# A change to a kernel

A Trainium2 kernel in Tile for eight cores. Each change is traced through the code before it is run; then its result is given, and at the end why.

## The inputs

From the reference program:

~~~python
D_MODEL = 1024
BATCH = 1
SEQ = 1024
DEPTH = 1
CHUNK = 64
POOL_WIDTH = 512
POOL_WINDOWS = (2, 4, 8, 16)
POOL_GROUPS = len(POOL_WINDOWS)
POOL_GROUP_DIM = POOL_WIDTH // POOL_GROUPS
HEAD_DIM = 64
N_Q_HEADS = 8
N_KV_HEADS = 2
GQA_GROUP = N_Q_HEADS // N_KV_HEADS
WINDOW = 128
WINDOW_CHUNKS = WINDOW // CHUNK
ROPE_THETA = 500000.0
ROT_DIM = HEAD_DIM // 4
Q_WIDTH = N_Q_HEADS * HEAD_DIM
KV_WIDTH = N_KV_HEADS * HEAD_DIM
IN_WIDTH = POOL_WIDTH + Q_WIDTH + 2 * KV_WIDTH + 2 * D_MODEL
SPLITS = (POOL_WIDTH,
          POOL_WIDTH + Q_WIDTH,
          POOL_WIDTH + Q_WIDTH + KV_WIDTH,
          POOL_WIDTH + Q_WIDTH + 2 * KV_WIDTH,
          POOL_WIDTH + Q_WIDTH + 2 * KV_WIDTH + D_MODEL)
PEER_HEADS = 8
PEER_QDIM = 256
PEER_HALF = PEER_QDIM // 2
N_KEYS = 128
N_EXPERTS = N_KEYS * N_KEYS
PEER_TOPK = 16
PEER_BLOCK = 128
EPS = 1e-6
kernel_name = "chunk_causal_pool_swa_peer_hybrid"
_drawn_inputs = setup_float32
def setup_float32(seed: int = 0) -> dict:
    key = jax.random.key(0)
    ks = jax.random.split(key, 17)
    f32 = jnp.float32
    n = lambda k, shape: jax.random.normal(k, shape, f32)
    return {
        "x": n(ks[0], (BATCH, SEQ, D_MODEL)),
        "g_mix": 1.0 + 0.02 * n(ks[1], (DEPTH, D_MODEL)),
        "w_in": n(ks[2], (DEPTH, D_MODEL, IN_WIDTH)) * D_MODEL ** -0.5,
        "w_pool_grp": n(ks[3], (DEPTH, POOL_GROUPS, POOL_GROUP_DIM, POOL_GROUP_DIM)) * POOL_GROUP_DIM ** -0.5,
        "pool_scale": 1.0 + 0.02 * n(ks[4], (DEPTH, POOL_WIDTH)),
        "attn_sinks": 0.5 * n(ks[5], (DEPTH, N_Q_HEADS)),
        "w_branch_pool": n(ks[6], (DEPTH, POOL_WIDTH, D_MODEL)) * POOL_WIDTH ** -0.5,
        "w_branch_attn": n(ks[7], (DEPTH, Q_WIDTH, D_MODEL)) * Q_WIDTH ** -0.5,
        "w_out": n(ks[8], (DEPTH, D_MODEL, D_MODEL)) * D_MODEL ** -0.5,
        "g_ffn": 1.0 + 0.02 * n(ks[9], (DEPTH, D_MODEL)),
        "w_peer_q": n(ks[10], (DEPTH, D_MODEL, PEER_HEADS * PEER_QDIM)) * D_MODEL ** -0.5,
        "peer_keys_1": n(ks[11], (DEPTH, N_KEYS, PEER_HALF)) * PEER_HALF ** -0.5,
        "peer_keys_2": n(ks[12], (DEPTH, N_KEYS, PEER_HALF)) * PEER_HALF ** -0.5,
        "expert_down": n(ks[13], (DEPTH, N_EXPERTS, D_MODEL)) * D_MODEL ** -0.5,
        "expert_up": n(ks[14], (DEPTH, N_EXPERTS, D_MODEL)) * PEER_HEADS ** -0.5,
        "g_final": 1.0 + 0.02 * n(ks[15], (D_MODEL,)),
    }
def setup_float32(seed=0):
    import zlib
    import numpy as np
    out = dict(_drawn_inputs(seed))
    spreads = {}
    factors = {'g_mix': 2.83, 'pool_scale': 9.47, 'attn_sinks': 64.0, 'g_final': 23.536, 'g_ffn': 22.391}
    for name, (base, spread) in spreads.items():
        noise = np.random.default_rng([zlib.crc32(name.encode()), seed]).standard_normal(out[name].shape)
        drawn = base * np.exp(spread * noise) if base else spread * noise
        out[name] = __import__('jax').numpy.asarray(drawn.astype(out[name].dtype))
    for name, factor in factors.items():
        out[name] = (out[name] * factor).astype(out[name].dtype)
    return out
def setup_inputs():
    return {k: jnp.asarray(v).astype(jnp.bfloat16) for k, v in setup_float32(0).items()}
~~~

## The kernel

This version passes the check below. Parts that the changes do not touch are left out, as marked.

~~~python
import numpy as np
import ml_dtypes
import concourse.bass as bass
import concourse.tile as tile
from concourse import mybir
BF = mybir.dt.bfloat16
F32 = mybir.dt.float32
I32 = mybir.dt.int32
ACTF = mybir.ActivationFunctionType
ALU = mybir.AluOpType
AX = mybir.AxisListType
CORES = ("core_a", "core_b", "hbm")
GROUPS = [list(range(8))]
CAND = [(0, 1, 16), (1, 2, 8), (2, 3, 5), (3, 4, 4), (4, 5, 3), (5, 8, 2), (8, 16, 1)]
NCAND = sum((a1 - a0) * nb for a0, a1, nb in CAND)
def input_shard_spec():
    return {
        "expert_down": (None, CORES, None),
        "expert_up": (None, CORES, None),
        "w_peer_q": (None, None, CORES),
    }
def _tables():
# ... lines 23 to 46 left out
    sel = np.zeros((128, 2, 32), np.float32)
# ... lines 48 to 59 left out
class _Mem:
    def __init__(self, pool, ranges):
        self.pool = pool
        self.free = [[a * 1024, b * 1024] for a, b in ranges]
    def tile(self, shape, dtype, name, at=None):
        n = int(np.prod(shape[1:])) * (2 if dtype == BF else 4)
        n = (n + 31) // 32 * 32
        if at is None:
            for r in self.free:
                if r[1] - r[0] >= n:
                    off = r[0]
                    r[0] += n
                    break
            else:
                raise ValueError(f"no room for {name}: {n}")
        else:
            off = int(at * 1024)
        return self.pool.tile(shape, dtype, name=name, offset=off)
def kernel(tc, ins, outs):
# ... lines 79 to 91 left out
    sy, ve, sc, pe, gp = nc.sync, nc.vector, nc.scalar, nc.tensor, nc.gpsimd
# ... lines 93 to 98 left out
    with ExitStack() as top:
        cp = top.enter_context(tc.tile_pool(name="const", bufs=1))
        def load(t, src, eng=sy):
            eng.dma_start(out=t, in_=src)
        tps = top.enter_context(tc.tile_pool(name="tps", bufs=2, space=bass.MemoryType.PSUM))
        ps = pps = top.enter_context(tc.tile_pool(name="ps", bufs=3, space=bass.MemoryType.PSUM))
        pb = top.enter_context(tc.tile_pool(name="pb", bufs=3, space=bass.MemoryType.PSUM))
        mp = top.enter_context(tc.tile_pool(name="mem", bufs=1))
        pp = _Mem(mp, [(132, 160)])
        pl = _Mem(mp, [(116, 132), (160, 188)])
        x_own = cp.tile([128, 1024], BF, name="x_own")
        x_win = pp.tile([128, 1024], BF, name="x_win")
        w_qkv = pp.tile([128, 8, 768], BF, name="w_qkv", at=64)
        idb = cp.tile([128, 128], BF, name="idb")
# ... lines 113 to 120 left out
        rope_o = pp.tile([128, 32], F32, name="rope_o")
        rope_w = pp.tile([64, 32], F32, name="rope_w")
        vecs = pp.tile([12, 128], BF, name="vecs")
        load(vecs[0:8], ins["g_mix"][0].rearrange("(k p) -> k p", p=128), gp)
        load(vecs[8:12], ins["pool_scale"][0].rearrange("(k p) -> k p", p=128), gp)
        g_ffn = pl.tile([128, 1024], BF, name="g_ffn")
        ones = cp.tile([1, 128], BF, name="ones")
        load(g_ffn[0:1], ins["g_ffn"][0:1, :], gp)
        gp.memset(ones[:], 1.0)
        sk_all = pp.tile([128, 8], BF, name="sk_all")
# ... lines 131 to 133 left out
        maskr = pp.tile([128, 64], BF, name="maskr")
        load(maskr[:], mask_d[bass.ds(pid, 1), :].to_broadcast((128, 64)))
        w_p = pp.tile([128, 8, 512], BF, name="w_p", at=76)
        for k2 in range(4):
            load(w_p[:, 2 * k2:2 * k2 + 2], w_in[:, 2 * k2:2 * k2 + 2, 0:512])
        w_gp = pp.tile([128, 8, 1024], BF, name="w_gp", at=32)
        load(w_gp[:, :, 0:512], w_in[:, :, 1280:1792])
        w_grp = pl.tile([128, 4, 128], BF, name="w_grp")
        band = pl.tile([128, 4, 128], BF, name="band")
        bandh = pl.tile([128, 4, 128], BF, name="bandh")
# ... lines 144 to 148 left out
        w_ga = pp.tile([128, 8, 1024], BF, name="w_ga", at=48)
        load(w_ga[:, :, 0:512], w_in[:, :, 2304:2816])
        load(w_ga[:, :, 512:1024], w_in[:, :, 2816:3328])
        w_bp = pp.tile([128, 4, 1024], BF, name="w_bp", at=84)
        w_ba = pp.tile([128, 4, 1024], BF, name="w_ba", at=92)
        wba = ins["w_branch_attn"][0].rearrange("(g j d) n -> g d j n", g=2, j=4)
        for hf in range(2):
# ... lines 156 to 159 left out
        w_out = pp.tile([128, 8, 1024], BF, name="w_out", at=100)
# ... lines 161 to 163 left out
        kb = cp.tile([128, 2, 128], BF, name="kb")
        load(kb[:, 0], ins["peer_keys_1"][0])
        load(kb[:, 1], ins["peer_keys_2"][0])
        wq = pp.tile([128, 8, 256], BF, name="wq", at=0)
        load(wq[:], ins["w_peer_q"][0].rearrange("(p k) n -> p k n", k=8))
        D = [pp.tile([128, 4, 1024], BF, name=f"D{q}", at=32 + 8 * q) for q in range(4)]
        def load_d(q, qa=range(4)):
            dq = ins["expert_down"][0][512 * q:512 * q + 512].rearrange("(g i) n -> i g n", i=32)
            for a in qa:
                load(D[q][32 * a:32 * a + 32].rearrange("p b (g n) -> p (b g) n", n=256), dq[:, :, 256 * a:256 * a + 256])
        load_d(0)
        load_d(1, range(1))
        cslot = cp.tile([128, NCAND], I32, name="cslot")
        sinkt = pp.tile([128, 2, 2, 2], BF, name="sinkt")
        for j2 in range(2):
            rw = slice(64 * j2, 64 * j2 + 64)
            for c in range(2):
                gp.tensor_copy(sinkt[rw, :, c], sk_all[rw].rearrange("p (g jp j2) -> p j2 g jp", g=2, jp=2)[:, j2])
        iota_k = cp.tile([128, 128], I32, name="iota_k")
        gp.iota(iota_k[:], pattern=[[1, 128]], base=0, channel_multiplier=0)
        iota_e = cp.tile([128, 128, 16], BF, name="iota_e")
        gp.tensor_copy(iota_e[:], iota_k[:].unsqueeze(2).to_broadcast((128, 128, 16)))
        nhalf = cp.tile([128, 2], F32, name="nhalf")
        gp.memset(nhalf[:], -0.5)
        wu = cp.tile([128, 256], BF, name="wu")
        ve.memset(wu[:], 0.0)
        def warm(n):
            wu_ps = pb.tile([128, 256], F32, name="wu_ps", tag="pb")
            for _ in range(n):
                pe.matmul(wu_ps[:], lhsT=wu[:, 0:128], rhs=wu[:], start=True, stop=True)
        top.enter_context(tc.manual_schedule(engines={mybir.EngineType.PE}))
        warm(21)
        def rstd(r, ss, p0=0, ss2=None):
            ve.tensor_scalar(out=r, in0=ss, scalar1=1e-6 if ss2 is None else ss2, scalar2=None if ss2 is None else 1e-6,
                             op0=ALU.add, op1=ALU.bypass if ss2 is None else ALU.add)
            gp.tensor_tensor(out=r, in0=r, in1=nhalf[p0:p0 + r.shape[0], 0:r.shape[1]], op=ALU.pow)
        def rstd_sc(r, ss, base):
            sc.activation(r, ss, ACTF.Sqrt, bias=base)
            ve.reciprocal(r, r)
        def mean_sq(junk, x, acc):
            sc.activation(junk, x, ACTF.Square, scale=1.0 / 32, accum_out=acc)
        junk = pl.tile([128, 1024], F32, name="junk")
        hT = pp.tile([128, 8, 192], BF, name="hT")
        gT = pp.tile([128, 12], F32, name="gT")
        tpv = tps.tile([128, 8, 128], BF, name="tp", tag="tp")
# ... lines 209 to 211 left out
        for hf in range(2):
            ks = slice(4 * hf, 4 * hf + 4)
            tp1 = tps.tile([128, 8, 128], BF, name="tp", tag="tp")
# ... lines 215 to 219 left out
        tp2 = tps.tile([128, 8, 128], BF, name="tp", tag="tp")
        for k in range(8):
            pe.transpose(tp2[:, k, 0:64], x_win[0:64, 128 * k:128 * k + 128], idb[0:64, 0:64])
        ve.tensor_tensor(out=hT[:, :, 0:64], in0=tp2[:, :, 0:64],
                         in1=gT[:, 0:8].unsqueeze(2).to_broadcast((128, 8, 64)), op=ALU.mult)
        ssx = pp.tile([128, 2], F32, name="ssx")
        r2 = pp.tile([128, 2], F32, name="r2")
# ... lines 227 to 229 left out
        rh = pp.tile([128, 1], F32, name="rh")
        ve.tensor_scalar(out=rh[:], in0=r2[:, 0:1], scalar1=0.5, scalar2=None, op0=ALU.mult)
        r_o, r_w = r2[:, 0:1], r2[:, 1:2]
        def mm8(ps, lo, hi, w, c0, c1):
            for k in range(8):
                pe.matmul(ps, lhsT=hT[:, k, lo:hi], rhs=w[:, k, c0:c1], start=(k == 0), stop=(k == 7))
        q_ps = pps.tile([128, 512], F32, name="q_ps", tag="ps")
        kv_ps = pps.tile([128, 512], F32, name="kv_ps", tag="ps")
        kvw_ps = pps.tile([128, 512], F32, name="kvw_ps", tag="ps")
# ... lines 239 to 243 left out
        q_sb = pp.tile([128, 4, 2, 64], BF, name="q_sb")
        k_sb = pp.tile([128, 2, 64], BF, name="k_sb")
        kw_sb = pp.tile([64, 2, 64], BF, name="kw_sb")
        v_own = pp.tile([128, 128], BF, name="v_own")
        v_win = pp.tile([128, 128], BF, name="v_win")
        def rope(ps, nh, n, tab, r, tag):
            a = pl.tile([n, nh, 16], F32, name="ra_" + tag)
            b = pl.tile([n, nh, 16], F32, name="rb_" + tag)
            bc = lambda lo, hi: tab[:, lo:hi].unsqueeze(1).to_broadcast((n, nh, hi - lo))
            for o, i, lo, hi in ((a[:], ps[:, :, 0:16], 0, 16), (b[:, :, 0:8], ps[:, :, 8:16], 16, 24),
                                 (b[:, :, 8:16], ps[:, :, 0:8], 24, 32)):
                ve.scalar_tensor_tensor(out=o, in0=i, scalar=r, in1=bc(lo, hi), op0=ALU.mult, op1=ALU.mult)
            return a, b
# ... lines 257 to 266 left out
        ve.tensor_tensor(out=k_sb[:, :, 0:16], in0=a[:], in1=b[:], op=ALU.add)
        sc.mul(kw_sb[:, :, 16:64], kvw[:, :, 16:64], r_w[0:64])
        a, b = rope(kvw, 2, 64, rope_w[:], r_w[0:64], "kw")
        ve.tensor_tensor(out=kw_sb[:, :, 0:16], in0=a[:], in1=b[:], op=ALU.add)
        sc.mul(v_own[:], kv_ps[:, 128:256], r_o)
        sc.mul(v_win[:], kvw_ps[:, 128:256], r_w)
        pw_ps = pb.tile([128, 512], F32, name="pw_ps", tag="pb")
        p_ps = pb.tile([128, 512], F32, name="p_ps", tag="pb")
        def pool_mm(ks):
            for k in ks:
                pe.matmul(pw_ps[:], lhsT=hT[:, k, 0:128], rhs=w_p[:, k], start=(k == 0), stop=(k == 7))
                pe.matmul(p_ps[:], lhsT=hT[:, k, 64:192], rhs=w_p[:, k], start=(k == 0), stop=(k == 7))
        ths = {}
        def gate(nm, hf, w):
            g_ps = pps.tile([128, 512], F32, name="g_ps", tag="ps")
            mm8(g_ps[:], 64, 192, w, 512 * hf, 512 * hf + 512)
            th = ths[nm, hf] = pl.tile([128, 512], F32, name=f"th_{nm}{hf}")
            return lambda: sc.activation(th[:], g_ps[:], ACTF.Tanh, scale=rh[:])
        pool_mm(range(8))
        qT = pp.tile([128, 2, 4, 64], BF, name="qT")
        kT = pp.tile([128, 192], BF, name="kT")
        tp3 = tps.tile([128, 8, 128], BF, name="tp", tag="tp")
# ... lines 289 to 292 left out
        p_hi = pp.tile([128, 512], BF, name="p_hi")
        p_lo = pp.tile([128, 512], BF, name="p_lo")
        pw_hi = pp.tile([128, 512], BF, name="pw_hi")
        pw_lo = pp.tile([128, 512], BF, name="pw_lo")
# ... lines 297 to 301 left out
        ve.scalar_tensor_tensor(out=p_lo[:], in0=p_ps[:], scalar=r_o, in1=p_hi[:], op0=ALU.mult, op1=ALU.subtract)
        ve.scalar_tensor_tensor(out=pw_lo[:], in0=pw_ps[:], scalar=r_w, in1=pw_hi[:], op0=ALU.mult,
                                op1=ALU.subtract)
        gate("gp", 0, w_gp)()
        exps = pp.tile([128, 8, 128], BF, name="exps")
        mx = pp.tile([128, 8], F32, name="mx")
        negm = pp.tile([128, 8], F32, name="negm")
        rs = pp.tile([128, 8], F32, name="rs")
        es = pp.tile([128, 8], F32, name="es")
        rinv = pp.tile([128, 8], F32, name="rinv")
        PT = pp.tile([128, 8, 128], BF, name="PT")
# ... lines 313 to 315 left out
        for g in range(2):
            h4 = slice(4 * g, 4 * g + 4)
            s_ps = pps.tile([128, 2, 2, 128], F32, name="s_ps", tag="ps")
# ... lines 319 to 330 left out
        def expo(g):
            h4 = slice(4 * g, 4 * g + 4)
            for bk in range(4 * g, 4 * g + 4):
                sc.activation(exps[:, bk], s_pss[g][:, bk // 2 % 2, bk % 2], ACTF.Exp, bias=negm[:, bk:bk + 1],
                              scale=0.125, accum_out=rs[:, bk:bk + 1])
            sc.activation(es[:, h4], es[:, h4], ACTF.Exp)
        def norm(g):
            h4 = slice(4 * g, 4 * g + 4)
            ve.tensor_tensor(out=rs[:, h4], in0=rs[:, h4], in1=es[:, h4], op=ALU.add)
            ve.reciprocal(rinv[:, h4], rs[:, h4])
            ve.tensor_tensor(out=exps[:, h4], in0=exps[:, h4], in1=rinv[:, h4].unsqueeze(2).to_broadcast((128, 4, 128)),
                             op=ALU.mult)
        pl_ps = pb.tile([128, 4, 128], F32, name="pl_ps", tag="pb")
# ... lines 344 to 349 left out
        pl_hi = pp.tile([128, 4, 128], BF, name="pl_hi")
        pl_lo = pp.tile([128, 4, 128], BF, name="pl_lo")
        sc.copy(pl_hi[:], pl_ps[:])
        ve.tensor_tensor(out=pl_lo[:], in0=pl_ps[:], in1=pl_hi[:], op=ALU.subtract)
        gb_pss = []
        for hf in range(2):
            gb_pss.append(pb.tile([128, 512], F32, name="gb_ps", tag="pb"))
# ... lines 357 to 359 left out
        yg_ps = pb.tile([128, 4, 128], F32, name="yg_ps", tag="pb")
# ... lines 361 to 363 left out
        yg = pp.tile([128, 4, 128], F32, name="yg")
        yg_hi = pp.tile([128, 4, 128], BF, name="yg_hi")
        yg_lo = pp.tile([128, 4, 128], BF, name="yg_lo")
        expo(1)
        norm(0)
        ve.tensor_tensor(out=yg[:], in0=yg_ps[:], in1=psc.unsqueeze(2).to_broadcast((128, 4, 128)), op=ALU.mult)
# ... lines 370 to 372 left out
        ve.tensor_tensor(out=yg_lo[:], in0=yg[:], in1=yg_hi[:], op=ALU.subtract)
        for hf in range(2):
            sc.copy(g_ffn[:, 512 * hf:512 * hf + 512], gb_pss[hf][:])
        gate("ga", 0, w_ga)()
        tp4 = tps.tile([128, 8, 128], BF, name="tp", tag="tp")
# ... lines 378 to 381 left out
        a_ps = pb.tile([128, 4, 128], F32, name="a_ps", tag="pb")
# ... lines 383 to 389 left out
        aT = pp.tile([128, 4, 128], BF, name="aT")
        ve.tensor_copy(aT[:], a_ps[:])
        m_sb = pl.tile([128, 1024], BF, name="m_sb")
        mT = pl.tile([128, 8, 128], BF, name="mT")
        def branch(hf, lhs, w):
            ps_ = pb.tile([128, 512], F32, name="br_ps", tag="pb")
            n = 0
            for g in range(4):
                for l in lhs:
                    pe.matmul(ps_[:], lhsT=l[:, g], rhs=w[:, g, 512 * hf:512 * hf + 512], start=(n == 0),
                              stop=(n == 4 * len(lhs) - 1))
                    n += 1
            return ps_
        def gated(nm, hf, y_ps):
            th = ths[nm, hf]
            ve.scalar_tensor_tensor(out=th[:], in0=th[:], scalar=1.0, in1=y_ps[:], op0=ALU.add, op1=ALU.mult)
        def merge(hf):
            cs = slice(512 * hf, 512 * hf + 512)
            ve.tensor_tensor(out=m_sb[:, cs], in0=ths["gp", hf][:], in1=ths["ga", hf][:], op=ALU.add)
        def merge_t(hf):
            tp5 = tps.tile([128, 8, 128], BF, name="tp", tag="tp")
            ks = slice(4 * hf, 4 * hf + 4)
            for k in range(4 * hf, 4 * hf + 4):
                pe.transpose(tp5[:, k], m_sb[:, 128 * k:128 * k + 128], idb[:])
            if hf == 0:
                sc.mul(mT[:, ks], tp5[:, ks], 0.5)
            else:
                ve.tensor_scalar(out=mT[:, ks], in0=tp5[:, ks], scalar1=0.5, scalar2=None, op0=ALU.mult)
# ... lines 418 to 424 left out
        x1 = cp.tile([128, 1024], F32, name="x1")
        ssf = pl.tile([128, 3], F32, name="ssf")
        r_f = cp.tile([128, 1], F32, name="r_f")
        oc = [slice(0, 512), slice(512, 768), slice(768, 1024)]
        o_pss = [pps.tile([128, 512], F32, name="o_ps", tag="ps") for _ in oc]
# ... lines 430 to 432 left out
        root = cp.tile([128, 1], F32, name="root")
        sc.activation(root[:], rh[:], ACTF.Sqrt)
        def out_mm(i, ks):
            for k in ks:
                pe.matmul(o_ps[i], lhsT=mT[:, k], rhs=w_out[:, k, oc[i]], start=False, stop=(k == 7))
# ... lines 438 to 445 left out
        hf32 = pl.tile([128, 1024], F32, name="hf32")
        hb = pl.tile([128, 1024], BF, name="hb")
        h_T = cp.tile([128, 8, 128], BF, name="h_T")
        def gain_f(i):
            ve.tensor_tensor(out=hf32[:, oc[i]], in0=o_ps[i], in1=g_ffn[:, oc[i]], op=ALU.mult)
# ... lines 451 to 453 left out
        ve.tensor_scalar(out=ssf[:, 0:1], in0=ssf[:, 0:1], scalar1=ssf[:, 1:2], scalar2=1e-6, op0=ALU.add, op1=ALU.add)
        gain_f(1)
        rstd_sc(r_f[:], ssf[:, 2:3], ssf[:, 0:1])
        ve.scalar_tensor_tensor(out=hb[:, oc[2]], in0=o_ps[2], scalar=r_f[:], in1=g_ffn[:, oc[2]], op0=ALU.mult, op1=ALU.mult)
        ve.tensor_scalar(out=hb[:, 0:256], in0=hf32[:, 0:256], scalar1=r_f[:], scalar2=None, op0=ALU.mult)
        sc.mul(hb[:, 256:768], hf32[:, 256:768], r_f[:])
        for hf in range(2):
            tp6 = tps.tile([128, 8, 128], BF, name="tp", tag="tp")
            for k in range(4):
                pe.transpose(tp6[:, k], hb[:].rearrange("t (p k) -> t k p", k=8)[:, 4 * hf + k], idb[:])
            for q2 in range(2):
                (ve.tensor_copy, sc.copy)[hf](h_T[:, 4 * hf + 2 * q2:4 * hf + 2 * q2 + 2], tp6[:, 2 * q2:2 * q2 + 2])
        for i in range(3):
            sc.copy(x1[:, oc[i]], o_ps[i])
        ep = _Mem(mp, [(184, 189)])
        hA = ep.tile([128, 8, 8, 128], BF, name="hA", at=64)
        GrP = [ep.tile([128, 2, 8, 16, 16], BF, name=f"GrP{g}", at=(80, 88, 132, 140)[g]) for g in range(4)]
        Gr = [GrP[j // 2][:, j % 2] for j in range(8)]
        Yr = {j: ep.tile([128, 1024], BF, name=f"Yr{j}", at=144 + 2 * j) for j in (6, 7)}
        YQ = [ep.tile([128, 8, 256], BF, name=f"YQ{g}", at=(96, 148, 152)[g]) for g in range(3)]
        Or = hA[:].rearrange("p r k t -> p r (k t)")
        up_src = ins["expert_up"][0].rearrange("(e p) d -> p e d", p=128)
        cc = top.enter_context(tc.collective(
            replica_groups=GROUPS, sems=19,
            shared_outs=[hA[:]] + [t[:] for t in GrP] + [t[:] for t in YQ] + [Yr[6][:], Yr[7][:]]))
        sh, sx, sg, sY, sO = cc.sems[0:4], cc.sems[4], cc.sems[5:7], cc.sems[7:14], cc.sems[14:19]
        for qk in range(4):
            kh = slice(2 * qk, 2 * qk + 2)
            cc.remote_dma_broadcast_einops(hA[:, :, kh], h_T[:, kh], remote_sem=sh[qk], repeat="R p k t -> S p R k t")
        for q, qa in ((1, range(1, 4)), (2, range(4)), (3, range(4))):
            for a in qa:
                gp.tensor_copy(D[q][32 * a:32 * a + 1, 0, 0:8], h_T[32 * a:32 * a + 1, 0, 0:8])
            load_d(q, qa)
        g_fin = cp.tile([128, 1024], BF, name="g_fin")
        sel = cp.tile([128, 2, 32], BF, name="sel")
        load(g_fin[:], ins["g_final"][:].unsqueeze(0).to_broadcast((128, 1024)))
        load(sel[:], sel_d[:, :, :])
        load(cslot[:], cslot_d[:, :])
        kT2 = ep.tile([128, 2, 128], BF, name="kT2")
        tpk = tps.tile([128, 8, 128], BF, name="tp", tag="tp")
# ... lines 494 to 496 left out
        PEO = mybir.EngineType.PE
        acts = [ep.tile([128, 4, 8, 128], BF, name=f"act{q}", at=100 + 8 * q) for q in range(4)]
        dTs = {}
        top.enter_context(tc.manual_schedule(engines={PEO, mybir.EngineType.DVE, mybir.EngineType.Activation}))
        def down_t(e):
            dTs[e] = ep.tile([128, 8, 128], BF, name=f"dT{e}", at=108 + 2 * e if e < 4 else 16 + 2 * (e % 6) if e % 6 < 4 else 172 + 2 * (e % 6))
            ve.transpose(out=dTs[e][:].rearrange("p k (g i) -> p g k i", g=4),
                         in_=D[e // 4][:, e % 4].rearrange("p (g j k) -> p g k j", g=4, k=8))
        aps = {}
        def down_mm(e, hf, ks=range(8)):
            if ks[0] == 0:
                aps[0] = ps.tile([128, 4, 128], F32, name="ac_ps", tag="ps")
            for k in ks:
                pe.matmul(aps[0][:], lhsT=dTs[e][:, k], rhs=hA[:, 4 * hf:4 * hf + 4, k], start=(k == 0), stop=(k == 7))
            if ks[-1] == 7:
                sc.activation(acts[e // 4][:, e % 4, 4 * hf:4 * hf + 4], aps[0][:], ACTF.Gelu_apprx_tanh)
        AB = {}
        def onehot(j, step):
            tt = slice(16 * j, 16 * j + 16)
            bc = lambda i: slots[:, i, tt].unsqueeze(1).to_broadcast((128, 128, 16))
            if step == 0:
                AB[j] = [ep.tile([128, 128, 16], BF, name=f"{n}{j}", at=a[j % 2])
                         for n, a in (("A", (160, 24)), ("B", (164, 28)), ("Gs", (168, 172)))]
            A, B, _ = AB[j]
# ... lines 521 to 526 left out
        def gmat(j, q):
            A, B, Gs = AB[j]
            g_ps = pb.tile([128, 4, 128], F32, name="gg_ps", tag="pb")
            for t in range(4):
                pe.matmul(g_ps[:, t], lhsT=B[:, :, 4 * q + t], rhs=A[:, :, 4 * q + t], start=True, stop=True)
            sc.copy(Gs[:, :, 4 * q:4 * q + 4].rearrange("p i t -> p t i"), g_ps[:])
            if q == 3:
                cc.remote_dma_broadcast_einops(Gr[j], Gs[:], remote_sem=sg[j // 4], rearrange="R p (S i) t -> S p R i t",
                                               sizes={"i": 16})
        for e in range(5):
            down_t(e)
        sp = ep.tile([128, 16, 128], F32, name="sp", at=124)
        qh = ep.tile([128, 2, 1024], BF, name="qh", at=116)
        ql = ep.tile([128, 2, 1024], BF, name="ql", at=120)
        warm(12)
        q_pss = [(ps, pb)[i % 2].tile([128, 512], F32, name="pq_ps", tag=("ps", "pb")[i % 2]) for i in range(4)]
        for kh in range(4):
            cc.wait_inc(sh[kh], 16, acquire=[hA[:, :, 2 * kh:2 * kh + 2]])
            for th_ in range(2):
                for f in range(2):
# ... lines 547 to 554 left out
        v16 = ep.tile([128, 16, 16], F32, name="v16")
        def top16(dst, src, cols):
            for c in cols:
                ve.max(out=dst[:, c, 0:8], in_=src[:, c])
            for c in cols:
                ve.match_replace(out=src[:, c], in_to_replace=dst[:, c, 0:8], in_values=src[:, c], imm_value=-3e38)
            for c in cols:
                ve.max(out=dst[:, c, 8:16], in_=src[:, c])
        def scores(t2):
            s_ps = pb.tile([128, 4, 128], F32, name="ps_ps", tag="pb")
            for i in range(4):
                tk, f = 2 * t2 + i // 2, i % 2
                ts_ = slice(128 * tk, 128 * tk + 128)
                pe.matmul(s_ps[:, i], lhsT=qh[:, f, ts_], rhs=kT2[:, f], start=True, stop=False)
                pe.matmul(s_ps[:, i], lhsT=ql[:, f, ts_], rhs=kT2[:, f], start=False, stop=True)
            for i in range(4):
                ve.scalar_tensor_tensor(
                    out=sp[:, 4 * t2 + i].bitcast(I32), in0=s_ps[:, i].bitcast(I32), scalar=-128,
                    in1=iota_k[:], op0=ALU.bitwise_and, op1=ALU.bitwise_or)
            top16(v16, sp, range(4 * t2, 4 * t2 + 4))
        res = {}
        def select():
            ii = ep.tile([128, 16, 16], I32, name="ii", at=4)
            ve.tensor_scalar(out=ii[:], in0=v16[:].bitcast(I32), scalar1=127, scalar2=None, op0=ALU.bitwise_and)
            i16x = ep.tile([128, 2, 16, 8, 16], BF, name="i16x", at=116)
            iv = ii[:].rearrange("p (h f) a -> p f a h", f=2)
            for f in range(2):
                gp.tensor_copy(i16x[:, f], iv[:, f].unsqueeze(3).to_broadcast((128, 16, 8, 16)))
            cand = ep.tile([128, 8, NCAND], F32, name="cand", at=5)
            vv = v16[:].rearrange("p (h f) a -> p f h a", f=2)
            k0 = 0
            for a0, a1, nb in CAND:
                na = a1 - a0
                o = cand[:, :, k0:k0 + na * nb].rearrange("p h (a b) -> p h a b", b=nb)
                i0 = vv[:, 0, :, a0:a1].unsqueeze(3).to_broadcast((128, 8, na, nb))
                i1 = vv[:, 1, :, 0:nb].unsqueeze(2).to_broadcast((128, 8, na, nb))
                ve.tensor_tensor(out=o, in0=i0, in1=i1, op=ALU.add)
                k0 += na * nb
            ve.scalar_tensor_tensor(
                out=cand[:].bitcast(I32), in0=cand[:].bitcast(I32), scalar=-256,
                in1=cslot[:].unsqueeze(1).to_broadcast((128, 8, NCAND)), op0=ALU.bitwise_and, op1=ALU.bitwise_or)
            t16 = ep.tile([128, 8, 16], F32, name="t16")
            top16(t16, cand, range(8))
            gt = res["gt"] = ep.tile([128, 8, 16], F32, name="gt", at=3)
            ve.tensor_tensor(out=gt[:], in0=t16[:], in1=t16[:, :, 0:1].to_broadcast((128, 8, 16)), op=ALU.subtract)
            ab_i = ep.tile([128, 2, 128], I32, name="ab_i", at=6.625)
            ab = ep.tile([128, 2, 128], BF, name="ab")
            tf = t16[:].rearrange("p h k -> p (h k)").bitcast(I32)
            ve.tensor_scalar(out=ab_i[:, 0], in0=tf, scalar1=4, scalar2=15, op0=ALU.logical_shift_right, op1=ALU.bitwise_and)
            ve.tensor_scalar(out=ab_i[:, 1], in0=tf, scalar1=15, scalar2=None, op0=ALU.bitwise_and)
            ve.tensor_copy(ab[:], ab_i[:])
            iota_a = ep.tile([128, 16, 128], BF, name="iota_a", at=176)
            gp.tensor_copy(iota_a[:], iota_k[:, 0:16].unsqueeze(2).to_broadcast((128, 16, 128)))
            eq = res["eq"] = ep.tile([128, 2, 16, 128], BF, name="eq", at=160)
            for f in range(2):
                ve.tensor_tensor(out=eq[:, f], in0=ab[:, f].unsqueeze(1).to_broadcast((128, 16, 128)),
                                 in1=iota_a[:], op=ALU.is_equal)
            ve.tensor_tensor(out=eq[:], in0=eq[:], in1=i16x[:].rearrange("p f a h k -> p f a (h k)"), op=ALU.mult)
            for n in (8, 4, 2, 1):
                ve.tensor_tensor(out=eq[:, :, 0:n], in0=eq[:, :, 0:n], in1=eq[:, :, n:2 * n], op=ALU.add)
        def gates():
            gt = res["gt"]
            sc.activation(gt[:], gt[:], ACTF.Exp)
            gs = ep.tile([128, 8], F32, name="gs")
            gb = res["gb"] = ep.tile([128, 128], BF, name="gb")
            ve.tensor_reduce(out=gs[:], in_=gt[:], op=ALU.add, axis=AX.X)
            ve.reciprocal(gs[:], gs[:])
            ve.tensor_tensor(out=gb[:].rearrange("p (h k) -> p h k", k=16), in0=gt[:],
                             in1=gs[:].unsqueeze(2).to_broadcast((128, 8, 16)), op=ALU.mult)
        up = [ep.tile([128, 4, 1024], BF, name=f"up{q}", at=8 * q) for q in range(2)]
        def load_up(q):
            if q > 1:
                up.append(ep.tile([128, 4, 1024], BF, name=f"up{q}", at=32 + 8 * q))
            load(up[q][:], up_src[:, 4 * q:4 * q + 4])
        def send_slots():
            eq, gb = res["eq"], res["gb"]
            tps1 = tps.tile([128, 8, 128], BF, name="tp", tag="tp")
            pe.transpose(tps1[:, 0], eq[:, 0, 0], idb[:])
            pe.transpose(tps1[:, 1], eq[:, 1, 0], idb[:])
            pe.transpose(tps1[:, 2], gb[:], idb[:])
            mine = ep.tile([128, 3, 128], BF, name="mine")
            sc.copy(mine[:], tps1[:, 0:3])
            cc.remote_dma_broadcast_einops(Yr[7][:, 0:384], mine[:].rearrange("p i t -> p (i t)"), remote_sem=sx,
                                           rearrange="R (S a) n -> S (R a) n", sizes={"a": 16})
        slots = Yr[7][:, 0:384].rearrange("p (i t) -> p i t", i=3)
        load_up(1)
        gsteps = 0
        for step in range(64):
# ... lines 643 to 646 left out
            if step == 3:
                for t in range(5, 8):
# ... lines 649 to 652 left out
            if step == 30:
                send_slots()
                for t in range(8, 12):
                    down_t(t)
                cc.wait_inc(sx, 16, acquire=[Yr[7][:, 0:384]])
                load_up(0)
                for st in (0, 2, 1):
# ... lines 660 to 674 left out
        Wt, Yt = {}, {}
        xh, xl = ep.tile([128, 1024], BF, name="xh", at=160), ep.tile([128, 1024], BF, name="xl", at=162)
        sc.copy(xh[:], x1[:])
        sc.activation(root[:], r_f[:], ACTF.Sqrt)
        gp.tensor_tensor(out=xl[:], in0=x1[:], in1=xh[:], op=ALU.subtract)
        def weight(j):
            if j % 4 == 0:
                cc.wait_inc(sg[j // 4], 64, acquire=[t[:] for t in GrP[j // 2:j // 2 + 2]])
            W = Wt[j] = ep.tile([128, 16, 8, 16], BF, name=f"W{j}", at=32 + 4 * (j % 2))
            for q in range(4):
                es_ = slice(4 * q, 4 * q + 4)
                ve.tensor_tensor(out=W[:, es_], in0=acts[q][:, :, :, 16 * j:16 * j + 16],
                                 in1=Gr[j][:, :, es_].rearrange("p r i t -> p i r t"), op=ALU.mult)
        parts = [slice(512, 1024), slice(256, 512), slice(0, 256)]
        def up_mm(j, hf, es=range(16)):
            if hf == 0:
                Yt[j] = ep.tile([128, 1024], BF, name=f"Y{j}", at=40 + 2 * (j % 2))
            cs = parts[hf] if j == 7 else slice(512 * hf, 512 * hf + 512)
            n = cs.stop - cs.start
            if es[0] == 0:
                yps[0] = ps.tile([128, 512], F32, name="y_ps", tag="ps")
            for e in es:
                pe.matmul(yps[0][:, 0:n], lhsT=Wt[j][:, e].rearrange("p r t -> p (r t)"), rhs=up[e // 4][:, e % 4, cs],
                          start=(e == 0), stop=(e == 15))
            if es[-1] != 15:
                return
            sc.copy(Yt[j][:, cs], yps[0][:, 0:n])
            if j == 7:
                cc.remote_dma_broadcast_einops(Yr[j][:, cs], Yt[j][:, cs], remote_sem=sY[4 + hf],
                                               rearrange="R (S a) n -> S (R a) n", sizes={"a": 16})
            elif j == 6 and hf == 1:
                cc.remote_dma_broadcast_einops(Yr[j][:], Yt[j][:], remote_sem=sY[3], rearrange="R (S a) n -> S (R a) n",
                                               sizes={"a": 16})
            elif j < 6:
                for q in (2 * hf, 2 * hf + 1):
                    p0 = 32 * q + 16 * (j % 2)
                    cc.remote_dma_broadcast_einops(YQ[j // 2][p0:p0 + 16], Yt[j][:, 256 * q:256 * q + 256],
                                                   remote_sem=sY[j // 2], rearrange="R (S a) n -> S a R n", sizes={"a": 16})
        yps, fin = [None], {"x": (xh, xl)}
        x1q = ep.tile([128, 3, 256], F32, name="x1q", at=16)
        gq = ep.tile([128, 256], BF, name="gq", at=19)
        for q in range(4):
            qp = slice(32 * q, 32 * q + 32)
            load(gq[qp], ins["g_final"][256 * q:256 * q + 256].unsqueeze(0).to_broadcast((32, 256)))
            for g in range(3):
                load(x1q[qp, g], x1[32 * g:32 * g + 32, 256 * q:256 * q + 256])
        def finish_pair(g):
            t4 = ep.tile([128, 4, 256], F32, name=f"t4{g}", at=44)
            xg = ep.tile([128, 256], F32, name=f"xq{g}", at=164)
            ob = ep.tile([128, 256], BF, name=f"oq{g}", at=176 + 0.5 * g)
            ss = cp.tile([128, 8], F32, name="ssq", tag="ssq", bufs=2)
            fin[g, 0] = xg, ob, ss
            cc.wait_inc(sY[g], 128, acquire=[YQ[g][:]])
            ve.tensor_tensor(out=t4[:], in0=YQ[g][:, 0:4], in1=YQ[g][:, 4:8], op=ALU.add)
            ve.tensor_tensor(out=t4[:, 0:2], in0=t4[:, 0:2], in1=t4[:, 2:4], op=ALU.add)
            ve.tensor_tensor(out=t4[:, 0], in0=t4[:, 0], in1=t4[:, 1], op=ALU.add)
            ve.tensor_tensor(out=t4[:, 0], in0=t4[:, 0], in1=x1q[:, g], op=ALU.add)
            mean_sq(ob[:], t4[:, 0], ss[:, 0:1])
            ve.tensor_tensor(out=xg[:], in0=t4[:, 0], in1=gq[:], op=ALU.mult)
            lo = slice(0, 32)
            for q in range(1, 4):
                gp.tensor_copy(ss[lo, q:q + 1], ss[32 * q:32 * q + 32, 0:1])
            for q in range(1, 4):
                gp.tensor_tensor(out=ss[lo, 4:5], in0=ss[lo, 0:1] if q == 1 else ss[lo, 4:5], in1=ss[lo, q:q + 1], op=ALU.add)
            gp.tensor_scalar(out=ss[lo, 4:5], in0=ss[lo, 4:5], scalar1=1e-6, scalar2=None, op0=ALU.add)
            gp.tensor_tensor(out=ss[lo, 5:6], in0=ss[lo, 4:5], in1=nhalf[lo, 0:1], op=ALU.pow)
            for q in range(1, 4):
                gp.tensor_copy(ss[32 * q:32 * q + 32, 5:6], ss[lo, 5:6])
        def scale_pair(g):
            xg, ob, ss = fin[g, 0]
            sc.mul(ob[:], xg[:], ss[:, 5:6])
            for q in range(4):
                cc.remote_dma_broadcast_einops(Or[32 * g:32 * g + 32, :, 256 * q:256 * q + 256], ob[32 * q:32 * q + 32],
                                               remote_sem=sO[g // 2], repeat="R p n -> S p R n")
        def finish(g, js):
            rows = slice(32 * g, 32 * g + 32)
            key = js[-1]
            xo = ep.tile([128, 1024], F32, name=f"xo{key}", at=44)
            xg = ep.tile([128, 1024], F32, name=f"xg{key}", at=164)
            ob = ep.tile([128, 1024], BF, name=f"ob{key}", at=176 + 2 * (key % 4 // 2) if key != 7 else 168)
            ss = cp.tile([128, 3], F32, name="ss", tag="ss", bufs=2)
            fin[key] = xg, ob, ss
            f_pss = []
            for hf in range(2):
                cs = slice(512 * hf, 512 * hf + 512)
                f_pss.append(pb.tile([128, 512], F32, name="fi_ps", tag="pb"))
                for jj in js:
                    if hf == 0 and jj == js[0]:
                        cc.wait_inc(sY[jj // 2], 16 * len(js), acquire=[Yr[jx][:] for jx in js])
                    pe.matmul(f_pss[hf][rows], lhsT=sel[:, jj % 2], rhs=Yr[jj][:, cs], start=(jj == js[0]),
                              stop=(jj == js[-1]))
                ve.tensor_tensor(out=xo[rows, cs], in0=f_pss[hf][rows], in1=x1[rows, cs], op=ALU.add)
            for hf in range(2):
                cs = slice(512 * hf, 512 * hf + 512)
                mean_sq(ob[rows, cs], xo[rows, cs], ss[rows, hf:hf + 1])
                ve.tensor_tensor(out=xg[rows, cs], in0=xo[rows, cs], in1=g_fin[rows, cs], op=ALU.mult)
        def finish7():
            rows = slice(96, 128)
            xg = ep.tile([128, 1024], F32, name="xg7", at=168)
            ob = ep.tile([128, 1024], BF, name="ob7", at=172)
            ss = cp.tile([128, 4], F32, name="ss7")
            f_pss = [(ps, pb, pb)[i].tile([128, 512], F32, name="fi_ps", tag=("ps", "pb", "pb")[i]) for i in range(3)]
            fs = [f_pss[i][rows, 0:c.stop - c.start] for i, c in enumerate(parts)]
            def gain(i):
                ve.tensor_tensor(out=xg[rows, parts[i]], in0=fs[i], in1=g_fin[rows, parts[i]], op=ALU.mult)
            for i, c in enumerate(parts):
                if i:
                    yield
                cc.wait_inc(sY[4 + i], 16, acquire=[Yr[7][:, c]])
                for n in range(2):
                    pe.matmul(fs[i], lhsT=idb[:, rows], rhs=fin["x"][n][:, c], start=(n == 0), stop=False)
                pe.matmul(fs[i], lhsT=sel[:, 1], rhs=Yr[7][:, c], start=False, stop=True)
                mean_sq(ob[rows, c], fs[i], ss[rows, i:i + 1])
                if i < 2:
                    gain(i)
            ve.tensor_scalar(out=ss[rows, 0:1], in0=ss[rows, 0:1], scalar1=ss[rows, 1:2], scalar2=1e-6,
                             op0=ALU.add, op1=ALU.add)
            rstd_sc(ss[rows, 3:4], ss[rows, 2:3], ss[rows, 0:1])
            ca, cb = slice(0, 256), slice(256, 1024)
            ve.scalar_tensor_tensor(out=ob[rows, 0:256], in0=fs[2], scalar=ss[rows, 3:4], in1=g_fin[rows, 0:256],
                                    op0=ALU.mult, op1=ALU.mult)
            ve.tensor_scalar(out=ob[rows, 256:512], in0=xg[rows, 256:512], scalar1=ss[rows, 3:4], scalar2=None, op0=ALU.mult)
            sc.mul(ob[rows, 512:1024], xg[rows, 512:1024], ss[rows, 3:4])
            ar = slice(112, 128)
            for i, c in enumerate((ca, cb)):
                cc.remote_dma_broadcast_einops(Or[ar, :, c], ob[ar, c], remote_sem=sO[3 + i], repeat="R p n -> S p R n")
            for i, c in enumerate((ca, cb)):
                cc.wait_inc(sO[3 + i], 16, acquire=[Or[ar, :, c]])
                load(out_v[ar, :, c], Or[ar, :, c])
        def scale(g, js):
            rows = slice(32 * g, 32 * g + 32)
            key = js[-1]
            xg, ob, ss = fin[key]
            rstd(ss[rows, 2:3], ss[rows, 0:1], 32 * g, ss[rows, 1:2])
            ve.tensor_scalar(out=ob[rows, 0:576], in0=xg[rows, 0:576], scalar1=ss[rows, 2:3], scalar2=None, op0=ALU.mult)
            sc.mul(ob[rows, 576:1024], xg[rows, 576:1024], ss[rows, 2:3])
            ar = slice(16 * js[0], 16 * js[-1] + 16)
            cc.remote_dma_broadcast_einops(Or[ar], ob[ar], remote_sem=sO[2],
                                           repeat="R p n -> S p R n")
        out_v = out[:, :].rearrange("(r a) n -> a r n", r=8)
        def store(lo, hi, i):
            ar = slice(16 * lo, 16 * hi)
            cc.wait_inc(sO[i], (128, 64, 16)[i], acquire=[Or[ar]])
            load(out_v[ar], Or[ar])
        weight(0)
        for j in range(7):
# ... lines 821 to 825 left out
            if j >= 2 and j % 2 == 0:
                scale_pair(j // 2 - 1)
            if j == 5:
                store(0, 4, 0)
        last = finish7()
        up_mm(7, 0, range(11))
        finish(3, (6,))
        up_mm(7, 0, range(11, 16))
        scale(3, (6,))
# ... lines 835 to 843 left out
~~~

## The check

Each version is built for the chip and then run in the instruction-level simulator with its race detector on. The run must end, and the outputs must be finite and agree with the reference within bounds. A version can fail by a data race, a semaphore race, a deadlock, NaN or inf, wrong values, a read of memory that it has not written, or a refusal by the build. The simulator fills memory that was never written with NaN and refuses most reads of bytes that still belong to an earlier tile. Tile gives a tile its slot at its first write; tiles of one tag take their slots in the order in which the code first writes them, while other ready work may be reordered; a deadlock over slots is found when the kernel is built.

## Change 1, to the kernel above

~~~diff
--- before.py
+++ after.py
@@ -172,7 +172,6 @@
             for a in qa:
                 load(D[q][32 * a:32 * a + 32].rearrange("p b (g n) -> p (b g) n", n=256), dq[:, :, 256 * a:256 * a + 256])
         load_d(0)
-        load_d(1, range(1))
         cslot = cp.tile([128, NCAND], I32, name="cslot")
         sinkt = pp.tile([128, 2, 2, 2], BF, name="sinkt")
         for j2 in range(2):
@@ -457,33 +456,32 @@
         ve.scalar_tensor_tensor(out=hb[:, oc[2]], in0=o_ps[2], scalar=r_f[:], in1=g_ffn[:, oc[2]], op0=ALU.mult, op1=ALU.mult)
         ve.tensor_scalar(out=hb[:, 0:256], in0=hf32[:, 0:256], scalar1=r_f[:], scalar2=None, op0=ALU.mult)
         sc.mul(hb[:, 256:768], hf32[:, 256:768], r_f[:])
-        for hf in range(2):
-            tp6 = tps.tile([128, 8, 128], BF, name="tp", tag="tp")
-            for k in range(4):
-                pe.transpose(tp6[:, k], hb[:].rearrange("t (p k) -> t k p", k=8)[:, 4 * hf + k], idb[:])
-            for q2 in range(2):
-                (ve.tensor_copy, sc.copy)[hf](h_T[:, 4 * hf + 2 * q2:4 * hf + 2 * q2 + 2], tp6[:, 2 * q2:2 * q2 + 2])
+        for q2 in range(4):
+            tp6 = (tps, pb)[q2 % 2].tile([128, 8, 128], BF, name="tp", tag=("tp", "pb")[q2 % 2])
+            for k in range(2):
+                pe.transpose(tp6[:, k], hb[:].rearrange("t (p k) -> t k p", k=8)[:, 2 * q2 + k], idb[:])
+            (ve.tensor_copy, sc.copy)[q2 % 2](h_T[:, 2 * q2:2 * q2 + 2], tp6[:, 0:2])
         for i in range(3):
             sc.copy(x1[:, oc[i]], o_ps[i])
         ep = _Mem(mp, [(184, 189)])
         hA = ep.tile([128, 8, 8, 128], BF, name="hA", at=64)
         GrP = [ep.tile([128, 2, 8, 16, 16], BF, name=f"GrP{g}", at=(80, 88, 132, 140)[g]) for g in range(4)]
         Gr = [GrP[j // 2][:, j % 2] for j in range(8)]
-        Yr = {j: ep.tile([128, 1024], BF, name=f"Yr{j}", at=144 + 2 * j) for j in (6, 7)}
-        YQ = [ep.tile([128, 8, 256], BF, name=f"YQ{g}", at=(96, 148, 152)[g]) for g in range(3)]
+        Yr = {7: ep.tile([128, 1024], BF, name="Yr7", at=158)}
+        YQ = [ep.tile([128, 8, 256], BF, name=f"YQ{g}", at=(96, 148, 152, 180)[g]) for g in range(4)]
         Or = hA[:].rearrange("p r k t -> p r (k t)")
         up_src = ins["expert_up"][0].rearrange("(e p) d -> p e d", p=128)
         cc = top.enter_context(tc.collective(
             replica_groups=GROUPS, sems=19,
-            shared_outs=[hA[:]] + [t[:] for t in GrP] + [t[:] for t in YQ] + [Yr[6][:], Yr[7][:]]))
+            shared_outs=[hA[:]] + [t[:] for t in GrP] + [t[:] for t in YQ] + [Yr[7][:]]))
         sh, sx, sg, sY, sO = cc.sems[0:4], cc.sems[4], cc.sems[5:7], cc.sems[7:14], cc.sems[14:19]
         for qk in range(4):
             kh = slice(2 * qk, 2 * qk + 2)
             cc.remote_dma_broadcast_einops(hA[:, :, kh], h_T[:, kh], remote_sem=sh[qk], repeat="R p k t -> S p R k t")
-        for q, qa in ((1, range(1, 4)), (2, range(4)), (3, range(4))):
-            for a in qa:
+        for q in range(1, 4):
+            for a in range(4):
                 gp.tensor_copy(D[q][32 * a:32 * a + 1, 0, 0:8], h_T[32 * a:32 * a + 1, 0, 0:8])
-            load_d(q, qa)
+            load_d(q)
         g_fin = cp.tile([128, 1024], BF, name="g_fin")
         sel = cp.tile([128, 2, 32], BF, name="sel")
         load(g_fin[:], ins["g_final"][:].unsqueeze(0).to_broadcast((128, 1024)))
@@ -533,7 +531,7 @@
             if q == 3:
                 cc.remote_dma_broadcast_einops(Gr[j], Gs[:], remote_sem=sg[j // 4], rearrange="R p (S i) t -> S p R i t",
                                                sizes={"i": 16})
-        for e in range(5):
+        for e in range(4):
             down_t(e)
         sp = ep.tile([128, 16, 128], F32, name="sp", at=124)
         qh = ep.tile([128, 2, 1024], BF, name="qh", at=116)
@@ -645,7 +643,7 @@
             if step < 4:
                 scores(step)
             if step == 3:
-                for t in range(5, 8):
+                for t in range(4, 8):
                     down_t(t)
                 select()
             if step == 20:
@@ -702,21 +700,19 @@
             if j == 7:
                 cc.remote_dma_broadcast_einops(Yr[j][:, cs], Yt[j][:, cs], remote_sem=sY[4 + hf],
                                                rearrange="R (S a) n -> S (R a) n", sizes={"a": 16})
-            elif j == 6 and hf == 1:
-                cc.remote_dma_broadcast_einops(Yr[j][:], Yt[j][:], remote_sem=sY[3], rearrange="R (S a) n -> S (R a) n",
-                                               sizes={"a": 16})
-            elif j < 6:
+            else:
                 for q in (2 * hf, 2 * hf + 1):
                     p0 = 32 * q + 16 * (j % 2)
                     cc.remote_dma_broadcast_einops(YQ[j // 2][p0:p0 + 16], Yt[j][:, 256 * q:256 * q + 256],
                                                    remote_sem=sY[j // 2], rearrange="R (S a) n -> S a R n", sizes={"a": 16})
         yps, fin = [None], {"x": (xh, xl)}
-        x1q = ep.tile([128, 3, 256], F32, name="x1q", at=16)
-        gq = ep.tile([128, 256], BF, name="gq", at=19)
+        x1q = ep.tile([128, 4, 256], F32, name="x1q", at=16)
+        gq = ep.tile([128, 256], BF, name="gq", at=20)
+        gp.memset(YQ[3][:], 0.0)
         for q in range(4):
             qp = slice(32 * q, 32 * q + 32)
             load(gq[qp], ins["g_final"][256 * q:256 * q + 256].unsqueeze(0).to_broadcast((32, 256)))
-            for g in range(3):
+            for g in range(4):
                 load(x1q[qp, g], x1[32 * g:32 * g + 32, 256 * q:256 * q + 256])
         def finish_pair(g):
             t4 = ep.tile([128, 4, 256], F32, name=f"t4{g}", at=44)
@@ -724,7 +720,7 @@
             ob = ep.tile([128, 256], BF, name=f"oq{g}", at=176 + 0.5 * g)
             ss = cp.tile([128, 8], F32, name="ssq", tag="ssq", bufs=2)
             fin[g, 0] = xg, ob, ss
-            cc.wait_inc(sY[g], 128, acquire=[YQ[g][:]])
+            cc.wait_inc(sY[g], 128 if g < 3 else 64, acquire=[YQ[g][:]])
             ve.tensor_tensor(out=t4[:], in0=YQ[g][:, 0:4], in1=YQ[g][:, 4:8], op=ALU.add)
             ve.tensor_tensor(out=t4[:, 0:2], in0=t4[:, 0:2], in1=t4[:, 2:4], op=ALU.add)
             ve.tensor_tensor(out=t4[:, 0], in0=t4[:, 0], in1=t4[:, 1], op=ALU.add)
@@ -744,30 +740,9 @@
             xg, ob, ss = fin[g, 0]
             sc.mul(ob[:], xg[:], ss[:, 5:6])
             for q in range(4):
-                cc.remote_dma_broadcast_einops(Or[32 * g:32 * g + 32, :, 256 * q:256 * q + 256], ob[32 * q:32 * q + 32],
-                                               remote_sem=sO[g // 2], repeat="R p n -> S p R n")
-        def finish(g, js):
-            rows = slice(32 * g, 32 * g + 32)
-            key = js[-1]
-            xo = ep.tile([128, 1024], F32, name=f"xo{key}", at=44)
-            xg = ep.tile([128, 1024], F32, name=f"xg{key}", at=164)
-            ob = ep.tile([128, 1024], BF, name=f"ob{key}", at=176 + 2 * (key % 4 // 2) if key != 7 else 168)
-            ss = cp.tile([128, 3], F32, name="ss", tag="ss", bufs=2)
-            fin[key] = xg, ob, ss
-            f_pss = []
-            for hf in range(2):
-                cs = slice(512 * hf, 512 * hf + 512)
-                f_pss.append(pb.tile([128, 512], F32, name="fi_ps", tag="pb"))
-                for jj in js:
-                    if hf == 0 and jj == js[0]:
-                        cc.wait_inc(sY[jj // 2], 16 * len(js), acquire=[Yr[jx][:] for jx in js])
-                    pe.matmul(f_pss[hf][rows], lhsT=sel[:, jj % 2], rhs=Yr[jj][:, cs], start=(jj == js[0]),
-                              stop=(jj == js[-1]))
-                ve.tensor_tensor(out=xo[rows, cs], in0=f_pss[hf][rows], in1=x1[rows, cs], op=ALU.add)
-            for hf in range(2):
-                cs = slice(512 * hf, 512 * hf + 512)
-                mean_sq(ob[rows, cs], xo[rows, cs], ss[rows, hf:hf + 1])
-                ve.tensor_tensor(out=xg[rows, cs], in0=xo[rows, cs], in1=g_fin[rows, cs], op=ALU.mult)
+                n = 32 if g < 3 else 16
+                cc.remote_dma_broadcast_einops(Or[32 * g:32 * g + n, :, 256 * q:256 * q + 256], ob[32 * q:32 * q + n],
+                                               remote_sem=sO[(0, 0, 1, 2)[g]], repeat="R p n -> S p R n")
         def finish7():
             rows = slice(96, 128)
             xg = ep.tile([128, 1024], F32, name="xg7", at=168)
@@ -800,21 +775,11 @@
                 cc.remote_dma_broadcast_einops(Or[ar, :, c], ob[ar, c], remote_sem=sO[3 + i], repeat="R p n -> S p R n")
             for i, c in enumerate((ca, cb)):
                 cc.wait_inc(sO[3 + i], 16, acquire=[Or[ar, :, c]])
-                load(out_v[ar, :, c], Or[ar, :, c])
-        def scale(g, js):
-            rows = slice(32 * g, 32 * g + 32)
-            key = js[-1]
-            xg, ob, ss = fin[key]
-            rstd(ss[rows, 2:3], ss[rows, 0:1], 32 * g, ss[rows, 1:2])
-            ve.tensor_scalar(out=ob[rows, 0:576], in0=xg[rows, 0:576], scalar1=ss[rows, 2:3], scalar2=None, op0=ALU.mult)
-            sc.mul(ob[rows, 576:1024], xg[rows, 576:1024], ss[rows, 2:3])
-            ar = slice(16 * js[0], 16 * js[-1] + 16)
-            cc.remote_dma_broadcast_einops(Or[ar], ob[ar], remote_sem=sO[2],
-                                           repeat="R p n -> S p R n")
+                load(out_v[ar, :, c], Or[ar, :, c], (sc, sy)[i])
         out_v = out[:, :].rearrange("(r a) n -> a r n", r=8)
         def store(lo, hi, i):
             ar = slice(16 * lo, 16 * hi)
-            cc.wait_inc(sO[i], (128, 64, 16)[i], acquire=[Or[ar]])
+            cc.wait_inc(sO[i], (128, 64, 64)[i], acquire=[Or[ar]])
             load(out_v[ar], Or[ar])
         weight(0)
         for j in range(7):
@@ -829,9 +794,9 @@
                 store(0, 4, 0)
         last = finish7()
         up_mm(7, 0, range(11))
-        finish(3, (6,))
+        finish_pair(3)
         up_mm(7, 0, range(11, 16))
-        scale(3, (6,))
+        scale_pair(3)
         store(4, 6, 1)
         up_mm(7, 1)
         up_mm(7, 2, range(8))
~~~

### Trace

**Step 1. The hunks in order.**
1. `load_d(1, range(1))` is removed from the prologue.
2. `tp6` becomes four tiles alternating tags `tp` and `pb`, two transposes each. `Yr6` goes. `YQ` gains a fourth tile at 180, which joins `shared_outs`. `D[1]` now loads entirely after `h_T`.
3. `down_t(4)` moves from before `warm(12)` to step 3.
4. The j=6 sends go to `YQ[3]` in four pieces on `sY[3]`.
5. `x1q` grows to four groups, `gq` moves to 20, and `gp.memset(YQ[3][:], 0.0)` is added.
6. `finish_pair` waits 64 for g=3; `scale_pair` sends 16 rows on `sO[2]` for g=3. `finish` and `scale` go.
7. The last store's first half moves to the ACT queue; `store` index 2 waits 64; the tail calls change.

**Step 2. `load_d`.** Does D[1] quarter 0 still get written before `down_t(4)`? `for q in range(1, 4): for a in range(4)` writes the token `D[q][32*a, 0, 0:8]` from `h_T`, then `load_d(q)` loads all four quarters. For q=1 that covers rows 0 to 127. `down_t(4)` reads `D[1][:, 0]` at step 3, after them in code. Every byte has a writer.

**Step 3. `tp6`.** A tile `[128, 8, 128]` BF is 2048 bytes, one bank, in either pool. For q2=0 columns k=0,1 go to `h_T[:, 0:2]`; for q2=3, k=6,7 go to `h_T[:, 6:8]`. Both source and destination index `2*q2 + k`, so the mapping matches the former `4*hf + k`. Only `tp6[:, 0:2]` is read, and both parts are written. The `pb` tag takes two more turns of three slots; each is evacuated by `sc.copy` before reuse, and the branch outputs were consumed by `gated` before `hb` could exist. No slot cycle appears here.

**Step 4. Counts.** For j=6, hf=0 sends q=0,1 and hf=1 sends q=2,3: four sends of 16 to `sY[3]`, total 64. The wait is `128 if g < 3 else 64`. For g=3 four sends go to `sO[(0, 0, 1, 2)[3]] = sO[2]`, total 64, and `(128, 64, 64)[2]` agrees. `sO[0]` still gets 2×64 and `sO[1]` 64. The counts close.

**Step 5. Rows of group 3.** For j=6, p0 = 32q + 0, so rows 0–15, 32–47, 64–79 and 96–111 arrive. Rows 16–31 of each quadrant are never sent, because j=7 still uses `Yr7`. `finish_pair(3)` adds all 128 partitions, so the memset supplies the zeros. Its sends use `ob[32*q:32*q+16]` into `Or[96:112]`; `finish7` covers 112 to 127. Values would be right if the memset precedes the arrivals.

**Step 6. `x1q` and `gq`.** `x1q` is 4×256×4 = 4096 bytes, 16 to 20. `gq` is 512 bytes, 20 to 20.5. The former holders are dT tiles at 16 to 24 (e = 6..9 and 12..15), local tiles whose last readers are `down_mm`. Their release is an ordinary local dependency. `xq3` at 164 to 165 and `oq3` at 177.5 to 178 stay clear of `xg7` at 168 to 172 and `ob7` at 172 to 174. These close.

**Step 7. The bytes of `YQ[3]`.** It holds 8×256×2 = 4096 bytes per partition: 180 to 184. Who else uses them? The unchanged `down_t` has
`at=108 + 2 * e if e < 4 else 16 + 2 * (e % 6) if e % 6 < 4 else 172 + 2 * (e % 6)`.
- e=4: e%6=4, offset 180.
- e=5: offset 182.
- e=6: offset 16.
- e=10: offset 180.
- e=11: offset 182.
- e=15: offset 22.

Each dT is 8×128×2 = 2048 bytes. So dT4 and dT10 fill 180–182, and dT5 and dT11 fill 182–184: all of `YQ[3]`, and all created after the `tc.collective(... shared_outs=...)` line that names it.

**Step 8. Do the other shared buffers have such a tenant?** hA is 64–80, GrP 80–96 and 132–148, YQ[0] 96–100, YQ[1] and YQ[2] 148–156, Yr7 158–160. After the collective opens, the printed tiles are acts 100–132, dT0–3 108–116, qh/ql/sp 116–132, A/B/Gs 160–176 and 24–32, eq 160–168, iota_a 176–180, W/Y/t4 32–48. None enters a shared range. `slots` reuses `Yr7` itself rather than a new tile. `YQ[3]` is the first shared buffer whose bytes are lent out after opening.

**Step 9. When is a shared buffer claimed?** hA gives the evidence. It lies over `w_qkv`, `w_ga` and other weights, and peers write it by `cc.remote_dma_broadcast_einops(hA[:, :, kh], ...)` directly after the collective opens, with no local write before that. The receiver must therefore have freed and claimed those bytes at the opening, and told its peers so. `YQ[3]` stands in the same list, so on this reading it holds 180–184 from the opening until its last local accessor, the `t4` add in `finish_pair(3)`.

**Step 10. What dT4 then meets.** `down_t(4)` at step 3 needs 180–182, owned by `YQ[3]`. Its release needs `finish_pair(3)`, which waits on `sY[3]` for Y6; Y6 needs `Wt[6]`, which reads `acts[q]` for all q; `acts[1][:, 0]` needs `down_mm(4, ...)`, which reads dT4. dT4 therefore waits for a release that depends on dT4. DVE is manually scheduled, so the transpose stays where it is written. A cycle over slots is found at build.

**Step 11. If the claim is instead taken at the first local write.** Then the memset is the first write, after dT11. Is it ordered before a peer's Y6? The peer's `weight(4)` waits on `sg[1]`, fed by this core's `gmat` sends, which do not depend on the memset. A path could run from the memset along the Pool queue to the `ss` copies of `finish_pair(0)`, `scale_pair(0)`, `sO[0]` and the peer's `store(0, 4, 0)`. It would reach Y6 if that wait and the send shared a queue, which the printed lines do not show. The fallback is a possible race on `YQ[3]`, or a pass.

**Step 12. The last stores.** `(sc, sy)[i]` puts the first half on ACT, a legal HWDGE issuer in the Trainium skill's DMA page. The halves are disjoint columns of `out_v`. `cc.wait_inc` with `Or[ar, :, c]` stands before each load.

**Step 13. Weighing.** Counts, shapes and the zero fill hold. The placement of `YQ[3]` over dT4, dT5, dT10 and dT11 does not. If shared buffers are claimed at opening, as hA requires, the build should find a slot cycle at dT4 on every schedule. Otherwise the unordered memset comes next, as a race. The exact claiming rule of the collective is not printed, which keeps some doubt. The forecast is a deadlock found at build.

Verdict before the run: it deadlocks (chance of passing: 24 in 100).

### Result

The version deadlocked.

~~~text
concourse.bass_interp.DeadlockException: Deadlock detected!
Tile dT4_885 (needed by I-886, InstStreamTranspose from kernel.py::501) is waiting for a slot of tag 'offset=184320 bytes=2048 bufs=1 align_bytes=32' of pool 'mem' (bufs=1); live tiles on the bytes of that tag's free slots: YQ3_641.
Tile up2_1143 (needed by I-1144, InstDMACopy from kernel.py::102) is waiting for a slot of tag 'offset=49152 bytes=8192 bufs=1 align_bytes=32' of pool 'mem' (bufs=1); all of that tag's slots are held by D2_176.
Tile up3_1375 (needed by I-1376, InstDMACopy from kernel.py::102) is waiting for a slot of tag 'offset=57344 bytes=8192 bufs=1 align_bytes=32' of pool 'mem' (bufs=1); all of that tag's slots are held by D3_177.
If the tiles on a line above must be live at the same time, raise bufs= for their tag or give some of them another tag.
If tiles on the same bytes must be live at the same time, give one of them other bytes, for example with offset= or a larger ring window.
Core 0, ins I-888, InstStreamTranspose from kernel.py::501 deadlocked waiting for instruction I-886, InstStreamTranspose from kernel.py::501 to start in instruction I-888
Core 0, ins I-890, InstStreamTranspose from kernel.py::501 deadlocked waiting for instruction I-888, InstStreamTranspose from kernel.py::501 to start in instruction I-890
Core 0, ins I-894, InstTensorScalarPtr from kernel.py::576 deadlocked waiting for instruction I-892, InstStreamTranspose from kernel.py::501 to start in instruction I-894
Core 0, ins I-896, InstTensorCopy from kernel.py::580 deadlocked waiting for instruction I-894, InstTensorScalarPtr from kernel.py::576 to complete in instruction I-896
Core 0, ins I-897, InstTensorCopy from kernel.py::580 deadlocked waiting for instruction I-894, InstTensorScalarPtr from kernel.py::576 to complete in instruction I-897
Core 0, ins I-899, InstTensorTensor from kernel.py::589 deadlocked waiting for instruction I-894, InstTensorScalarPtr from kernel.py::576 to start in instruction I-899
[cut]
~~~

## Trying a fix

Step 10 found this fault. The message's first line confirms it: offset=184320 is 180 KiB, dT4 needs 2048 bytes there, and YQ3 is live. The up2 and up3 lines, held by D2 and D3, look like consequences. The repair tried here rehouses dT4, dT5, dT10 and dT11, and orders the step 11 memset.

~~~diff
--- before.py
+++ after.py
@@ -498,5 +498,5 @@
         top.enter_context(tc.manual_schedule(engines={PEO, mybir.EngineType.DVE, mybir.EngineType.Activation}))
         def down_t(e):
-            dTs[e] = ep.tile([128, 8, 128], BF, name=f"dT{e}", at=108 + 2 * e if e < 4 else 16 + 2 * (e % 6) if e % 6 < 4 else 172 + 2 * (e % 6))
+            dTs[e] = ep.tile([128, 8, 128], BF, name=f"dT{e}", at=108 + 2 * e if e < 4 else 16 + 2 * (e % 6) if e % 6 < 4 else 168 + 2 * (e % 6))
             ve.transpose(out=dTs[e][:].rearrange("p k (g i) -> p g k i", g=4),
                          in_=D[e // 4][:, e % 4].rearrange("p (g j k) -> p g k j", g=4, k=8))
@@ -534,4 +534,5 @@
         for e in range(4):
             down_t(e)
+        gp.memset(YQ[3][:], 0.0)
         sp = ep.tile([128, 16, 128], F32, name="sp", at=124)
         qh = ep.tile([128, 2, 1024], BF, name="qh", at=116)
@@ -602,5 +603,5 @@
             ve.tensor_scalar(out=ab_i[:, 1], in0=tf, scalar1=15, scalar2=None, op0=ALU.bitwise_and)
             ve.tensor_copy(ab[:], ab_i[:])
-            iota_a = ep.tile([128, 16, 128], BF, name="iota_a", at=176)
+            iota_a = ep.tile([128, 16, 128], BF, name="iota_a", at=24)
             gp.tensor_copy(iota_a[:], iota_k[:, 0:16].unsqueeze(2).to_broadcast((128, 16, 128)))
             eq = res["eq"] = ep.tile([128, 2, 16, 128], BF, name="eq", at=160)
@@ -632,4 +633,5 @@
             pe.transpose(tps1[:, 2], gb[:], idb[:])
             mine = ep.tile([128, 3, 128], BF, name="mine")
+            sc.copy(mine[:, 0, 0:8], YQ[3][:, 0, 0:8])
             sc.copy(mine[:], tps1[:, 0:3])
             cc.remote_dma_broadcast_einops(Yr[7][:, 0:384], mine[:].rearrange("p i t -> p (i t)"), remote_sem=sx,
@@ -709,5 +711,4 @@
         x1q = ep.tile([128, 4, 256], F32, name="x1q", at=16)
         gq = ep.tile([128, 256], BF, name="gq", at=20)
-        gp.memset(YQ[3][:], 0.0)
         for q in range(4):
             qp = slice(32 * q, 32 * q + 32)
~~~

The four dT tiles move to 176-180, and iota_a to 24-28, which A1 takes only after the slots have been exchanged. The memset now precedes a small ACT copy into mine, which the slot send follows; every peer's Y6 needs those slots, so no arrival can precede the zeros. The risks are a left-out tile at 24-28 or 176-180, a rule against touching a shared buffer after the opening, and the left-out tail. A pass is likely. Chance of passing: 77 in 100.

The patched version passed the check.

The run confirms that offsets 176 and 178 with `iota_a` at 24 break the cycle; the patched version was not run on a chip. It cures the overlap and keeps the whole change. The moved memset and the copy into `mine` were not tested alone, so a need for them is unproven; the copy adds a wait on the memset. "The message's first line" is the second. Bytes 156 to 158, free without `Yr6`, could house dT4 and dT10. The risks named at left-out lines were guesses.

## Why change 1 failed

A buffer in `shared_outs` owns its bytes from the collective's opening, well before the place in the code where its first local access stands. So `YQ[3]` held 180 to 184 when `down_t(4)` asked for 180 to 182, and its release needs `finish_pair(3)`, which comes after dT4. The same `down_t` line was safe in the passing kernel because no shared buffer lay at 180 to 184; `Yr6` lay at 156.

On a chip. The build stops while the instructions are being ordered, so no program exists and nothing reaches a chip.

The trace in hindsight. The forecast was right. Step 7's address arithmetic with step 10's cycle decided it. Step 9 is false in "lies over `w_qkv`, `w_ga` and other weights": `w_ga` is 16384 bytes at 48 to 64, while `hA` is 64 to 80; the overlap is with `w_qkv` (64 to 76) and `w_p` (76 to 84). The inference survives on `w_qkv`. Step 12's "The halves", and the "first half" of step 1, item 7, are 256 and 768 of 1024 columns, though disjoint. Step 8's list of printed tiles is not complete: it leaves out `up`, `i16x`, `xh`, `xl`, `x1q` and others, though none of these enters a shared range. Step 11 treats a `cc.wait_inc` as a wait that sits on a queue; it holds none itself, and here it is the later load of `Or` in `store` that waits.

Steps 9 and 13 rested on a guess about when a shared buffer is claimed; the message settles that YQ3 was live before dT4. Step 11's alternative, a claim only after dT11, did not happen. The memset cannot have moved ahead to make the claim: of tiles placed by offset that overlap, Tile keeps the first writes in program order, and the memset stands after dT11. That leaves the opening, which names `YQ[3]` in `shared_outs`. Its second fault, the memset unordered against peers' Y6, is not shown: no run reported that race, and the patched version orders the memset before the slot send, so its pass does not tell whether the former place was unsafe.

To carry over. When a change adds a buffer to a collective's `shared_outs` at a fixed offset, compute the offset of every tile first written after the collective opens, conditional `at=` expressions included, and check that none needs those bytes before the buffer's last reader.
